# A change to a kernel

A Trainium2 kernel in raw Bass. Each change is traced through the code before it is run; then its result is given, and at the end why.

## The inputs

From the reference program:

~~~python
D_MODEL = 1024
BATCH = 1
SEQ = 256
DEPTH = 2
DEC_BATCH = 8
DEC_SEQ = 1
PAST_LEN = 2048
PAGE_SIZE = 128
GLA_HEADS = 4
GLA_DK = D_MODEL // 2 // GLA_HEADS
GLA_DV = D_MODEL // GLA_HEADS
GLA_RANK = 16
GLA_NORMALIZER = 16.0
GLA_CHUNK = 64
ATT_HEADS = 16
ATT_KV_HEADS = 4
ATT_DH = D_MODEL // ATT_HEADS
IDX_HEADS = 8
IDX_DH = 64
TOPK_MAX = 256
ATT_QBLK = 32
N_BUCKETS = 32
MAX_DISTANCE = 128
N_EXPERTS = 64
TOP_K = 8
N_GROUPS = 8
TOPK_GROUPS = 4
EXPERT_FF = 256
SHARED_FF = 256
ROUTE_SCALE = 2.5
MOE_BLK = 128
EPS = 1e-6
N_GLA_LAYERS = (DEPTH + 1) // 2
N_DSA_LAYERS = DEPTH // 2
kernel_name = 'gla_dsa_moe_hybrid_step'
~~~

The reference program's inputs, by name, type and shape:

~~~text
x_prompt: float32 [1, 256, 1024]
x_sample: float32 [8, 1, 1024]
c_prompt: float32 [1, 1024]
c_sample: float32 [8, 1024]
state_gla: float32 [1, 8, 4, 128, 256]
cache_k: float32 [1, 160, 128, 4, 64]
cache_v: float32 [1, 160, 128, 4, 64]
cache_idx_k: float32 [1, 160, 128, 64]
page_table: int32 [8, 16]
rel_bias: float32 [32, 16]
w_ada: float32 [2, 1024, 6144]
b_ada: float32 [2, 6144]
norm_mix: float32 [2, 1024]
norm_ffn: float32 [2, 1024]
norm_final: float32 [1024]
gla_w_in: float32 [1, 1024, 3088]
gla_w_g2: float32 [1, 16, 512]
gla_b_g2: float32 [1, 512]
gla_gnorm: float32 [1, 256]
gla_w_out: float32 [1, 1024, 1024]
dsa_w_in: float32 [1, 1024, 2120]
dsa_idx_ln_g: float32 [1, 64]
dsa_idx_ln_b: float32 [1, 64]
dsa_w_out: float32 [1, 1024, 1024]
moe_w_router: float32 [2, 1024, 64]
moe_router_bias: float32 [2, 64]
moe_w_gate: float32 [2, 64, 1024, 256]
moe_w_up: float32 [2, 64, 1024, 256]
moe_w_down: float32 [2, 64, 256, 1024]
shared_w_gate: float32 [2, 1024, 256]
shared_w_up: float32 [2, 1024, 256]
shared_w_down: float32 [2, 256, 1024]
~~~

## The kernel

This version passes the check below. Parts that the changes do not touch are left out, as marked.

~~~python
from contextlib import ExitStack
import math
import numpy as np
import concourse.bass as bass
from concourse import mybir
from concourse.bass import IndirectOffsetOnAxis, ds
F32 = mybir.dt.float32
BF16 = mybir.dt.bfloat16
I32 = mybir.dt.int32
U32 = mybir.dt.uint32
ALU = mybir.AluOpType
ACT = mybir.ActivationFunctionType
AX = mybir.AxisListType.X
P = 128
D = 1024
KT = D // P
SEQ, DEC = 256, 8
TOK = SEQ + DEC
# ... lines 19 to 21 left out
NE, TOPK, NG, TOPG, FF = 64, 8, 8, 4, 256
CAP = 64
NOV = 34
NB = NE + NOV
# ... lines 26 to 55 left out
def constants():
    c = {k: np.zeros((P, w), np.float32) for k, (_, w) in CONST.items()}
# ... lines 58 to 85 left out
for _name, _w in (("iota", 256), ("e8", 128), ("lb", 33), ("m0", 8), ("kslot", 2), ("left", 1), ("selfneg", 1), ("is15", 1),
                  ("par", 2), ("rbmask", 16), ("dist0", 1)):
# ... lines 88 to 92 left out
def dsa_constants():
    c = {k: np.zeros((P, w), np.float32) for k, (_, w) in DSAC.items()}
# ... lines 95 to 107 left out
    c["par"][:] = np.where(p // 16 % 2 == np.arange(2)[None, :], 0.0, 1e6)
# ... lines 109 to 118 left out
def build(nc, ins, outs):
    ctx = ExitStack()
    with ctx:
# ... lines 122 to 124 left out
        def S(name):
            if name not in sems:
                sems[name] = ctx.enter_context(nc.semaphore(name))
            return sems[name]
        class Chain:
            def __init__(self, eng, name):
                self.eng, self.sem, self.n, self.base = eng, S(name), 0, None
            def __call__(self, ins):
                ins.then_inc(self.sem, 1)
                self.n += 1
                self.eng.wait_ge(self.sem, self.n if self.base is None else self.base + self.n)
# ... lines 136 to 140 left out
        def wait_alone(eng, name, value):
            eng.wait_ge(name, value)
            eng.sem_inc(S("passed"), 1)
        PS = ctx.enter_context(nc.psum_tensor("PS", [P, 8, 512], F32))
# ... lines 145 to 162 left out
        AW = 17088
        arena = sb("arena", [P, AW])
        def carver(width=AW):
            at = [0]
            def take(*shape, dt=F32):
                n = int(np.prod(shape))
                words = n if dt != BF16 else (n + 1) // 2
                ap = arena[:, at[0]:at[0] + words]
# ... lines 171 to 183 left out
        dv = Chain(dve, "dve_chain")
# ... lines 185 to 200 left out
        prior = {}
        def plan(n, signals=True, at=None):
            got = []
            for i in range(n):
                s = W.slot() if at is None else at[i % len(at)]
# ... lines 206 to 244 left out
        for _ in range(3):
# ... lines 246 to 250 left out
        after = [(it_sh[0][0] + i) % WS for i in range(1, WS)]
# ... lines 252 to 267 left out
        tk = carver()
        xrow = tk(TT, D)
        crow = tk(D)
        crow2 = tk(D)
# ... lines 272 to 343 left out
        def pe_ada_rows(l, i, b=0):
            item = it_ada[l][i]
            s, _ = item
# ... lines 347 to 350 left out
            elif n >= 1:
                pe.wait_ge(S("mod_rows"), n)
            for t in range(3):
                for kk in range(2):
                    for g in range(4):
                        m = pe.matmul(PS[32 * g:32 * g + 32, b + t // 2, 256 * (t % 2):256 * (t % 2) + 256],
                                      cT[:, 2 * g + kk, :], wide(s)[:, 2 * g + kk, 256 * t:256 * t + 256],
                                      start=(kk == 0), stop=(kk == 1), skip_group_check=True)
# ... lines 359 to 390 left out
        norm_sq = arena[:, 0:KT * TOK].rearrange("p (k t) -> p k t", k=KT)
        XSQ = [0, 1, 9, 17, 25]
        def act_norm(n, sqbuf, b, between=None):
# ... lines 394 to 400 left out
            if between is not None:
# ... lines 402 to 409 left out
        def pe_norm_tile(n, k):
            pe.wait_ge(S("x_sq"), XSQ[n] + k + 1)
            m = pe.matmul(PS[:, 0, 0:TOK], K["ones1024"], norm_sq[:, k, :], start=(k == 0), stop=(k == KT - 1), skip_group_check=True)
# ... lines 413 to 418 left out
        def dve_mod_scale(l, part):
            modT = modT2[:, l]
            scale = modT[:, 24 * part + 8:24 * part + 16, :]
            v0 = (VROW["ffn"] if part else VROW["mix"]) + 8 * l
            dv(dve.tensor_scalar(modA[:], scale, 1.0, None, ALU.add))
            dv(dve.tensor_tensor(modA[:], modA[:], bc(vT[:, v0:v0 + 8], 2, 9), ALU.mult))
        def dve_modulate(l, part):
            shift = modT2[:, l, 24 * part:24 * part + 8, :]
            for k in range(KT):
                dve.tensor_scalar(hT[:, k, 0:SEQ], hT[:, k, 0:SEQ], modA[:, k, 0:1], shift[:, k, 0:1], ALU.mult, ALU.add)
            dv(dve.tensor_tensor(hT[:, :, SEQ:TOK], hT[:, :, SEQ:TOK], modA[:, :, 1:9], ALU.mult))
            dve.tensor_tensor(hT[:, :, SEQ:TOK], hT[:, :, SEQ:TOK], shift[:, :, 1:9], ALU.add).then_inc(S("h_ready"), 1)
        def dve_norm(n, l, part, b):
            dve_mod_scale(l, part)
            dve_rms(n)
            dve_modulate(l, part)
        def add_gated(k, src, modT, g0, tmp):
            dve.scalar_tensor_tensor(out=xT[:, k, 0:SEQ], in0=src[:, 0:SEQ], scalar=modT[:, g0 + k, 0:1],
                                     in1=xT[:, k, 0:SEQ], op0=ALU.mult, op1=ALU.add)
            dv(dve.tensor_tensor(tmp, src[:, SEQ:TOK], modT[:, g0 + k, 1:9], ALU.mult))
            dv(dve.tensor_tensor(xT[:, k, SEQ:TOK], xT[:, k, SEQ:TOK], tmp, ALU.add))
        tk = carver()
        pT = tk(24, TOK)
        qe, ke, qb, cL, kd, dL = (tk(GH, SEQ) for _ in range(6))
# ... lines 443 to 451 left out
        kmask = arena[:, kd0:kd0 + 2048].rearrange("p (b j n) -> p b j n", b=DEC, j=2)
        qm = rstd[:, 0:256].rearrange("p (h b c) -> p h b c", h=GH, c=DEC)
        on = [hT.rearrange("p k t -> p (k t)")[:, D * T:D * T + (D if T < 2 else GDV)] for T in range(TT)]
        oms, ors = modA[:, 0, :], modA[:, 1, :]
        lg0 = kd0 + 2048 + 2048
        Lg = arena[:, lg0:lg0 + GH * TOK].rearrange("p (h t) -> p h t", h=GH)
        spare = arena[:, 16064:17088]
# ... lines 459 to 462 left out
        sbuf = [arena[:, o:o + 1024].rearrange("p (h v) -> p h v", h=GH) for o in (0, 1024, 8 * TOK, 8 * TOK + 1024, 6336 + 1024, 12480, 13504, 14528)]
# ... lines 464 to 475 left out
        def pe_gla():
# ... lines 477 to 486 left out
            for m_ in range(24):
# ... lines 488 to 492 left out
                elif m_ == 16:
                    pe.wait_ge(S("proj_dve"), 16)
                elif m_ >= 18:
# ... lines 496 to 523 left out
        def pe_gla_core(step):
# ... lines 525 to 529 left out
            elif step == 1:
# ... lines 531 to 535 left out
            elif step == 2:
# ... lines 537 to 541 left out
            elif step == 3:
                pe.wait_ge(S("gla_dve"), GD["v_tok"] + 2)
                for h in range(GH):
                    q = slice(64 * (h % 2), 64 * (h % 2) + DEC)
                    pe.matmul(PS[q, 4, (h // 2) * P:(h // 2 + 1) * P], pT[:, 4 + h, SEQ:TOK], K["ident"], start=True, stop=True)
                    for v in range(2):
                        m = pe.matmul(PS[q, 5, (h // 2) * GDV + v * P:(h // 2) * GDV + (v + 1) * P], pT[:, 8 + 2 * h + v, SEQ:TOK], K["ident"], start=True, stop=True)
                m.then_inc(S("gla_pe"), 1)
            elif step == 4:
                pe.wait_ge(S("gla_dve"), GD["kmask"] + 1)
                pe_updates(0)
            elif step == 5:
                pe_within(0)
            elif step == 6:
                pe_across(1)
            elif step == 7:
                pe_updates(1)
        def pe_updates(T):
            if T:
                pe.wait_ge(S("state"), 2 * T)
            for h in range(GH):
                for o in range(2):
                    r = slice(CH * o, CH * o + CH)
# ... lines 565 to 567 left out
        def pe_within(T):
            if T:
                pe.wait_ge(S("on_ready"), 1)
            for h in range(GH):
                m = pe.matmul(PS[:, 6 + h // 2, (h % 2) * GDV:(h % 2 + 1) * GDV], attS[:, T, h, :], vtok[:, T, h * GDV:(h + 1) * GDV],
                              start=(h % 2 == 0), stop=False, skip_group_check=True)
        def pe_across(c):
            pe.wait_ge(S("state"), c)
            q = slice(CH * (c % 2), CH * (c % 2) + CH)
            for h in range(GH):
                m = pe.matmul(PS[q, 6 + h // 2, (h % 2) * GDV:(h % 2 + 1) * GDV], qb[:, h, c * CH:(c + 1) * CH], Sst[(c - 1) % 2][:, h, :],
                              start=False, stop=True, skip_group_check=True)
            m.then_inc(S("across"), 1)
        def pe_gla_rest():
# ... lines 582 to 586 left out
            for h in range(GH):
                pe.matmul(PS[32 * h:32 * h + 32, 0, 0:GDV], K["expand"][64:P, 0:32], cst[64:P, 0:GDV], start=True, stop=False, skip_group_check=True)
# ... lines 589 to 607 left out
        def pe_outer(b):
            if b >= 2:
                pe.wait_ge(S("sstate"), b - 1)
            for j in range(2):
                for o in range(2):
                    r = slice(64 * o, 64 * o + DEC)
                    m = pe.matmul(PS[:, 2 + 2 * (b % 2) + o, j * GDV:(j + 1) * GDV], kmask[r, b, j, :], vv[r, j, :], start=True, stop=True)
            m.then_inc(S("outer"), 1)
        def pe_sample_o(b):
            pe.wait_ge(S("sstate"), b + 1)
            for h in range(GH):
                m = pe.matmul(PS[32 * h:32 * h + DEC, 0, 0:GDV], qm[:, h, b, :], sbuf[b % NS][:, h, :], start=False, stop=(b == DEC - 1),
                              skip_group_check=True)
# ... lines 621 to 657 left out
        def dve_gla():
# ... lines 659 to 661 left out
            for m_ in range(16):
# ... lines 663 to 673 left out
                if m_ == 5:
                    dve.wait_ge(S("softplus"), 1)
                    for h in range(GH):
                        dv(dve.tensor_tensor_scan(cL[:, h, :], K["scanm"], Lg[:, h, 0:SEQ], 0.0, ALU.mult, ALU.add))
                    c4 = cL.rearrange("p h (c t) -> p (h c) t", t=CH)
                    d4 = dL.rearrange("p h (c t) -> p (h c) t", t=CH)
                    dve.tensor_tensor(d4, c4, c4[:, :, 31:32].broadcast_to([P, GH * 4, CH]), ALU.subtract).then_inc(S("gla_dve"), 1)
                if m_ == 9:
                    dve.wait_ge(S("exps"), 2)
                    dve.tensor_tensor(d4, c4, c4[:, :, 63:64].broadcast_to([P, GH * 4, CH]), ALU.subtract).then_inc(S("gla_dve"), 1)
                if m_ == 12:
                    dve.wait_ge(S("proj_dve"), 8)
                    dve.wait_ge(S("exps"), 4)
                    q4, k4 = pT[:, 0:4, 0:SEQ], pT[:, 4:8, 0:SEQ]
# ... lines 688 to 693 left out
            for b in range(DEC):
                ins_ = dve.tensor_copy(qm[:, :, b, b], pT[:, 0:4, SEQ + b])
# ... lines 696 to 707 left out
            for o in range(2):
                r = slice(64 * o, 64 * o + DEC)
                dve.tensor_copy(vv[r], PS[r, 5, :].rearrange("p (j v) -> p j v", j=2))
            for o in range(2):
                r = slice(64 * o, 64 * o + DEC)
# ... lines 713 to 736 left out
            for v in range(2):
                ins_ = dve.tensor_tensor(oT[:, v::2, SEQ:TOK], PS[:, 1, v * P:(v + 1) * P].rearrange("p (h x) -> p h x", h=GH)[:, :, 0:DEC],
                                         pT[:, 16 + v:24:2, SEQ:TOK], ALU.mult)
# ... lines 740 to 775 left out
        def act_gla():
# ... lines 777 to 784 left out
            act.activation(eg, Lg[:, :, SEQ:TOK], ACT.Exp, scale=-1 / 16)
# ... lines 786 to 810 left out
        def pool_gla():
            pool.wait_ge(S("gla_dve"), GD["kmask"] + 1)
            for b in range(4):
                pool.dma_start(sbuf[b], ins["state_gla"][0, b].rearrange("h d v -> d h v")).then_inc(S(f"sstate_in{b}"), 16)
            pool.wait_ge(S("proj_act"), 8)
            for v in range(2):
                ins_ = pool.tensor_scalar(pT[:, 16 + v:24:2, :], pT[:, 16 + v:24:2, :], vT[:, 40 + v:41 + v], None, ALU.mult)
            ins_.then_inc(S("r_scaled"), 1)
            pool.wait_ge(S("state"), 4)
            pool.wait_ge(S("across"), 3)
            for b in range(4, DEC):
                pool.dma_start(sbuf[b], ins["state_gla"][0, b].rearrange("h d v -> d h v")).then_inc(S(f"sstate_in{b}"), 16)
            pool.dma_start(outs["gla_p"][0, 0].rearrange("h d v -> d h v"), Sst[1]).then_inc(S("out_pool"), 16)
            for b in range(DEC):
                store_state(b)
            pool.wait_ge(S("sstate_out"), 16 * DEC)
        def store_state(b):
            pool.wait_ge(S("sstate"), b + 1)
            pool.dma_start(outs["gla_s"][0, b].rearrange("h d v -> d h v"), sbuf[b % NS]).then_inc(S("sstate_out"), 16)
        tk = carver()
        tk.at[0] = KT * TOK
        sgS, hsS = tk(2, TOK), tk(2, TOK)
        xg = [tk(D) for _ in range(2)]
        xgT = [tk(KT, P) for _ in range(2)]
        hrow = arena[:, tk.at[0]:tk.at[0] + TT * D].rearrange("p (t n) -> p t n", t=TT)
        ysb = [tk(D) for _ in range(2)]
# ... lines 837 to 843 stand in the diff
        gm = tk(24, 8)
        Mf, Wt = tk(TT, NE), tk(TT, NE)
        gs, rank = tk(24), tk(24)
        top8 = tk(TT, 8)
        wsum = tk(TT)
        Mb = tk(TT, NE, dt=BF16)
        Qall, Rall, Rres = tk(TT, NB), tk(TT, NB), tk(TT, NB)
        MV = tk(NB, TT, 5, dt=BF16)
        QT, RT = tk(TT, P), tk(TT, P)
        cnt, nch, base, ovt = tk(1), tk(1), tk(1), tk(4)
        OV, OVb, OVc = tk(NOV), tk(NOV), tk(NOV)
        Lp = tk(NB // 2, 5)
        LW = tk(NB // 2, 2)
        t1, t2, t3 = (tk(NB // 2) for _ in range(3))
        gidx = tk(NB // 2 + 3).bitcast(I32)
        gi = tk(2).bitcast(I32)
# ... lines 860 to 865 stand in the diff
        rb = mrow[:, 512:512 + NE]
        hrow_d = [nc.dram_tensor(f"h_rows{l}", (TOK, D), F32, kind="Internal").ap() for l in range(2)]
        PER = dict(route_w=32, logits=1, hrow_T=3, hrow_sb=3, route_exp=1, sh_gu=1, mask=1, place=1,
                   sh_h=1, nch=1, base=1, places=1, QR_T=1, OV=1,
                   over_T=1, sh_silu=1, hrow_out=48, acc=1, lists=7, sel=7, sel_used=7, sh_acc=1)
        PER["route_pe"], PER["route_dve"] = 10, 6
        RP = {'logits': 0, 'hrow_T0': 1, 'e_T': 2, 'hrow_T1': 3, 'hrow_T2': 4, 'place': 5, 'sh_gu': 6, 'base': 7, 'QR_T': 8, 'over_T': 9}
        RD = {'e': 0, 'mask': 1, 'places': 2, 'nch': 3, 'sh_h': 4, 'OV': 5}
        def M(l, name):
            return S(f"{name}_{l}")
        def expert_w(l, e):
            wg, wu, wd = (ins[f"moe_w_{x}"][l][e] if isinstance(e, int) else ins[f"moe_w_{x}"][l][ds(e, 1)].rearrange("a k n -> (a k) n")
                          for x in ("gate", "up", "down"))
            return [wg.rearrange("(p k) n -> p (k n)", k=KT), wu.rearrange("(p k) n -> p (k n)", k=KT),
                    wd.rearrange("(k p) n -> p k n", p=P)]
        def load_expert(s, e, l, sem):
            for t, src in enumerate(expert_w(l, e)):
                dst = ring[:, s, t, :]
                if t == 2:
                    dst = dst.rearrange("p (k n) -> p k n", k=2)
                sp.dma_start(dst, src).then_inc(sem, 16)
        def sp_router(l):
            if l:
                sp.wait_ge(S("mix_in"), 2)
            else:
                sp.wait_ge(S("mod_fold"), 8)
# ... lines 892 to 901 left out
        def sp_experts(l):
# ... lines 903 to 908 left out
            n2 = sp.value_load(npr[0:1, 0:1], min_val=1, max_val=NOV // 2)
            with sp.Fori(0, n2) as i:
                later = (i + 31) >> 5
                for u in range(2):
                    e = sp.value_load(eid[0:1, ds(i * 2 + u, 1)], min_val=0, max_val=NE - 1)
                    sp.wait_ge(M(l, "y"), later * 2 + i * 2 + (NE - WS + u + 1))
                    load_expert(it_ex[l][u][0], e, l, M(l, f"over_loaded{u}"))
            sp.wait_ge(M(l, "y"), n2 * 2 + NE)
# ... lines 917 to 920 left out
        def pe_route(l):
# ... lines 922 to 976 left out
            pe.matmul(PS[:, 4, 256:466].rearrange("p (a n) -> p a n", a=2), K["ident"], hT[:, 0:2, TOK:TOK + 105], start=True, stop=True, skip_group_check=True)
            for kk in range(2):
                for T in range(2):
                    for j in range(2):
                        pe.matmul(PS[:, 2 * T + j, :], hsS[:, kk, T * P:(T + 1) * P], wd2[:, kk, 512 * j:512 * j + 512],
                                  start=(kk == 0), stop=(kk == 1), skip_group_check=True)
                for j in range(4):
                    m = pe.matmul(PS[32 * j:32 * j + DEC, 4, 0:256], hsS[:, kk, SEQ:TOK], wd2[:, kk, 256 * j:256 * j + 256],
                                  start=(kk == 0), stop=(kk == 1), skip_group_check=True)
# ... lines 986 to 992 left out
                m = pe.matmul(PS[:, 5, T * NOV:(T + 1) * NOV], QT[0:NE, T, :], OV[0:NE, :], start=True, stop=False)
                m = pe.matmul(PS[:, 5, T * NOV:(T + 1) * NOV], K["ones1024"][0:NE, :], OVc[0:NE, :], start=False, stop=True)
                m = pe.matmul(PS[:, 5, 128 + T * NOV:128 + (T + 1) * NOV], RT[0:NE, T, :], OV[0:NE, :], start=True, stop=True)
            m = pe.matmul(PS[0:1, 5, 256:256 + NOV], K["pcol"][0:NE, :], OV[0:NE, :], start=True, stop=True)
            m = pe.matmul(PS[0:1, 5, 304:305], K["ones"][0:NE, :], nch[0:NE, :], start=True, stop=True)
            m.then_inc(S("route_pe"), 1)
            pe.wait_ge(S("over_sb"), l + 1)
            pe_lists(l, 3)
        def list_at(i):
            return PS[:, 4, 70 * i - 24:70 * i + 46] if i >= 4 else PS[:, (3, 7, 6, 5)[i], 0:70]
        def pe_lists(l, i):
            pe.wait_ge(S("sel"), PER["sel"] * l + i + 1)
            if i >= 5:
                pe.wait_ge(S("lists"), PER["lists"] * l + i)
            for m2 in range(7 * i, 7 * i + 7):
                for T in range(TT):
                    m = pe.matmul(list_at(i)[:, 10 * (m2 - 7 * i):10 * (m2 - 7 * i) + 10].rearrange("p (b c) -> p b c", c=5), Sel[:, T, m2 - 7 * i, :],
                                  MV[:, 2 * m2:2 * m2 + 2, T, :], start=(T == 0 and i < 4), stop=(T == TT - 1), skip_group_check=True)
            m.then_inc(S("sel_used"), 1)
        def pe_turn_half(l, m, src, nth, half):
            if half == 0:
                wait_alone(pe, M(l, f"gathered{src}"), nth * 16 + 16)
            else:
                pe.wait_ge(M(l, "xgT"), m * 2 + 1)
            xv = xg[src].rearrange("t (p k) -> t k p", k=KT)
# ... lines 1018 to 1041 stand in the diff
            b = u % 2
            par = 1 if over else u // 2
            last = None if isinstance(h2, int) and h2 == 0 else h2 - 1
            def add(*chunks):
                if last is not None:
                    pe_add_pair(l, last, 1 if over else 1 - par, chunks)
            if b == 0:
                pe.wait_ge(M(l, "xgT"), h2 * 2 + 2)
            wait_alone(pe, wsem, wval)
            gu = ring[:, s, 0:2, :].rearrange("p g (k n) -> p g k n", k=KT)
            rows = xgT[0 if over else par]
            for k in range(KT):
                for half in range(2):
# ... lines 1055 to 1075 stand in the diff
            if not isinstance(n, int) or n >= 1:
                pe.wait_ge(M(l, "ysb"), n)
            for kk in range(2):
                for j in range(2):
# ... lines 1080 to 1086 stand in the diff
        apart = 1
        def main_and_overflow(eng, l, body, between=None):
            for i in range(apart):
                for u in range(WS):
                    body(i, i * WS + u, i * 2 + u // 2, u, False)
            if between is not None:
                between()
            with eng.Fori(apart, NE // WS) as i:
                for u in range(WS):
                    body(i, i * WS + u, i * 2 + u // 2, u, False)
            eng.wait_ge(S("lists"), PER["lists"] * l + 7)
            n2 = eng.value_load(npr[0:1, 0:1], min_val=1, max_val=NOV // 2)
            with eng.Fori(0, n2) as i:
                for u in range(2):
                    body(i, i * 2 + (NE + u), i + NE // 2, u, True)
            return n2
        def pe_experts(l):
            pe.wait_ge(S("lists"), PER["lists"] * l + 4)
            def body(i, n, h2, u, over):
                s, first = it_ex[l][u]
                if over:
                    pe_body(l, i, n, h2, u, s, M(l, f"over_loaded{u}"), i * 48 + 48, over)
                else:
                    pe_body(l, i, n, h2, u, s, S(f"slot_loaded{s}"), i * 48 + 48 * first, over)
                if isinstance(n, int) and n < 3:
                    pe_lists(l, n + 4)
            pe_turn_half(l, 0, 0, 0, 0)
            pe_turn_half(l, 0, 0, 0, 1)
# ... lines 1115 to 1124 stand in the diff
                m = pe.transpose(PS[:, k // 4, P * (k % 4):P * (k % 4) + P], ysb[0][:, k * P:(k + 1) * P], K["ident"])
                if k % 4 == 3:
                    m.then_inc(S("acc_T"), 1)
            pe.wait_ge(S("acc_row1"), 2 * l + 1)
            for k in range(KT):
                q = slice(32 * (k // 2), 32 * (k // 2) + DEC)
                m = pe.transpose(PS[:, 4 + k // 2, DEC * (k % 2):DEC * (k % 2) + DEC], accS[q, P * (k % 2):P * (k % 2) + P], K["ident"][q, q])
            m.then_inc(S("acc_T"), 1)
            pe.wait_ge(S("acc_row1"), 2 * l + 2)
            for k in range(KT):
                m = pe.transpose(PS[:, 2 + k // 4, P * (k % 4):P * (k % 4) + P], ysb[1][:, k * P:(k + 1) * P], K["ident"])
                if k % 4 == 3:
                    m.then_inc(S("acc_T"), 1)
        def dve_split(b0, b1):
            part = lambda c: MV[:, b0:b1, :, c].rearrange("p b t -> p t b")
            dv(dve.tensor_copy(part(2), Rall[:, :, b0:b1]))
            dv(dve.tensor_tensor(Rres[:, :, b0:b1], Rall[:, :, b0:b1], part(2), ALU.subtract))
            dv(dve.tensor_copy(part(3), Rres[:, :, b0:b1]))
            dv(dve.tensor_tensor(Rres[:, :, b0:b1], Rres[:, :, b0:b1], part(3), ALU.subtract))
            dv(dve.tensor_copy(part(4), Rres[:, :, b0:b1]))
        def dve_route(l):
            for b in range(2):
                dve.memset(xg[b], 0.0)
            dve.memset(gidx, 0)
            dve.tensor_tensor_scan(iot, K["ones"].broadcast_to([P, TOK]), K["ones"].broadcast_to([P, TOK]), -1.0, ALU.mult, ALU.add)
            dve.tensor_copy(MV[:, :, :, 0], bc(K["pcol"].broadcast_to([P, TT]), 1, NB))
# ... lines 1151 to 1165 left out
            dv(dve.tensor_tensor(v4(c2), bc(g3, 2, 8), bc(g3, 3, 8), ALU.is_equal))
# ... lines 1167 to 1177 left out
            dv(dve.tensor_scalar(Mf, rep, GONE, None, ALU.is_equal))
# ... lines 1179 to 1201 left out
            dv(dve.tensor_scalar(OVb[0:NE, :], K["iota"][0:NE, :], base[0:NE, :], None, ALU.subtract))
# ... lines 1203 to 1216 left out
            dve.tensor_copy(Qall[:, :, NE:NB], PS[:, 5, 0:TT * NOV].rearrange("p (t e) -> p t e", e=NOV))
            dve.tensor_copy(Rall[:, :, NE:NB], PS[:, 5, 128:128 + TT * NOV].rearrange("p (t e) -> p t e", e=NOV))
            dve.tensor_copy(eid[0:1, :], PS[0:1, 5, 256:256 + NOV])
            dv(dve.tensor_scalar(nprf[0:1, :], PS[0:1, 5, 304:305], 0.5, 0.25, ALU.mult, ALU.add))
            dve.tensor_scalar(npr[0:1, :], nprf[0:1, :], 1.0, None, ALU.max).then_inc(S("over_sb"), 1)
            dve_split(NE, NB)
            dve_sel(l, 3)
            dve_list(l, 3)
        def dve_sel(l, i):
            if i:
                dve.wait_ge(S("sel_used"), PER["sel_used"] * l + i)
            for T in range(TT):
                ins_ = dve.tensor_tensor(Sel[:, T].rearrange("p m (b s) -> p (m b) s", b=2), bc(slotB[:], 1, 14),
                                         bc(Qall[:, T, 14 * i:14 * i + 14], 2, CAP), ALU.is_equal)
            ins_.then_inc(S("sel"), 1)
        def dve_list(l, i):
            dve.wait_ge(S("sel_used"), PER["sel_used"] * l + i + 1)
            g = slice(7 * i, 7 * i + 7)
            for b in range(2):
                q = slice(CAP * b, CAP * b + CAP)
                ins_ = dve.tensor_copy(Lp[q, g], list_at(i)[q].rearrange("p (m b c) -> p b m c", b=2, c=5)[:, b])
            dv(ins_)
            dve.scalar_tensor_tensor(out=t1[:, g], in0=Lp[:, g, 1], scalar=128.0, in1=Lp[:, g, 0], op0=ALU.mult, op1=ALU.add)
            dve.tensor_scalar(t3[:, g], Lp[:, g, 1], 0.5, float(OOB), ALU.is_lt, ALU.mult)
            dv(dve.tensor_tensor(t2[:, g], Lp[:, g, 2], Lp[:, g, 3], ALU.add))
            dve.tensor_scalar(LW[:, g, 0], t1[:, g], -128.0, None, ALU.add)
# ... lines 1243 to 1264 stand in the diff
            dve.wait_ge(S("acc"), 3 * l + 1)
            dve.tensor_copy(accS, PS[0:104, 4, 0:256]).then_inc(S("acc_row1"), 1)
            dve.wait_ge(S("acc"), 3 * l + 3)
            dve.tensor_copy(ysb[1].rearrange("p (b n) -> p b n", b=2), PS[:, 2:4, :]).then_inc(S("acc_row1"), 1)
            turned = lambda T, k: PS[:, 2 * T + k // 4, P * (k % 4):P * (k % 4) + P]
            for k in range(KT):
                if k % 4 == 0:
                    dve.wait_ge(S("acc_T"), 5 * l + (k // 4 + 1))
                dve.scalar_tensor_tensor(out=xT[:, k, 0:P], in0=turned(0, k), scalar=modT2[:, l, 40 + k, 0:1], in1=xT[:, k, 0:P], op0=ALU.mult, op1=ALU.add)
            dve.wait_ge(S("acc_T"), 5 * l + 3)
            for j in range(4):
                ins_ = dve.tensor_tensor(mix8[:, 2 * j:2 * j + 2, :], PS[:, 4 + j, 0:2 * DEC].rearrange("p (k t) -> p k t", t=DEC),
                                         modT2[:, l, 40 + 2 * j:42 + 2 * j, 1:9], ALU.mult)
            dv(ins_)
            dve.tensor_tensor(xT[:, :, SEQ:TOK], xT[:, :, SEQ:TOK], mix8, ALU.add)
            for k in range(KT):
                if k % 4 == 0:
                    dve.wait_ge(S("acc_T"), 5 * l + (k // 4 + 4))
                dve.scalar_tensor_tensor(out=xT[:, k, P:SEQ], in0=turned(1, k), scalar=modT2[:, l, 40 + k, 0:1],
                                         in1=xT[:, k, P:SEQ], op0=ALU.mult, op1=ALU.add).then_inc(S("ffn_added"), 1)
            dve.wait_ge(S("ffn_added"), KT * (l + 1))
            dve.sem_inc(S("x_new"), 1)
        def act_combine(l):
            act.wait_ge(S("acc"), 3 * l + 2)
            act.copy(ysb[0].rearrange("p (b n) -> p b n", b=2), PS[:, 0:2, :]).then_inc(S("acc_row0"), 1)
        def act_route(l):
            act.copy(eT[0:NE, TOK:TP], hT[0:NE, 0, TOK:TP])
            route_pe(act, l, "logits")
            act.activation(eT[0:NE, 0:TOK], PS[0:NE, 0, 0:TOK], ACT.Exp, scale=-1.0).then_inc(S("route_exp"), 1)
            for T in range(TT):
                n = P if T < 2 else DEC
                route_pe(act, l, f"hrow_T{T}")
                act.copy(hrow[0:n, T, :], PS[0:n, 1 + 2 * T:3 + 2 * T, :].rearrange("p b n -> p (b n)")).then_inc(S("hrow_sb"), 1)
                act.wait_ge(S("hrow_sb"), PER["hrow_sb"] * l + (T + 1))
                act.dma_start(hrow_d[l][T * P:T * P + n, :], hrow[0:n, T, :]).then_inc(S("hrow_out"), 16)
            route_pe(act, l, "sh_gu")
            act.activation(sgS, PS[:, 4:6, 0:TOK], ACT.Silu).then_inc(S("sh_silu"), 1)
        def act_experts(l):
            def body(i, n, h2, u, over):
                b = u % 2
                par = 1 if over else u // 2
                into = 0 if over else 1 - par
                act.wait_ge(M(l, "gu"), n + 1)
                act.activation(sg[b], PS[:, 5, 0:P], ACT.Silu).then_inc(M(l, "sg"), 1)
                act.wait_ge(M(l, "th"), n + 1)
                act.copy(hTt[b], PS[:, 5, 256:384]).then_inc(M(l, "hT"), 1)
                turns = b == int(over)
# ... lines 1312 to 1318 stand in the diff
                act.copy(ysb[par][q, 512:D], PS[CAP:P, 7, :]).then_inc(M(l, "ysb"), 1)
                if turns:
                    evict_half(h2 + 1, into, 1)
            def evict_half(m, into, half):
                act.wait_ge(M(l, "tx"), m * 2 + (half + 1))
                act.copy(xgT[into][:, 4 * half:4 * half + 4, :].rearrange("p k c -> p (k c)"), bank(6)).then_inc(M(l, "xgT"), 1)
            evict_half(0, 0, 0)
            evict_half(0, 0, 1)
            main_and_overflow(act, l, body)
        def pool_experts(l):
            def all_lists():
                pool.wait_ge(S("lists"), PER["lists"] * l + 7)
            pool.wait_ge(S("lists"), PER["lists"] * l + 1)
            pool.wait_ge(S("hrow_out"), PER["hrow_out"] * l + 48)
            def gather(m, into):
                pool.tensor_copy(gi[:, into:into + 1], gidx[:, ds(m, 1)]).then_inc(M(l, "gi"), 1)
                wait_alone(pool, M(l, "gi"), m + 1)
                pool.indirect_dma_start(out=xg[into], out_offset=None, in_=hrow_d[l],
                                        in_offset=IndirectOffsetOnAxis(ap=gi[:, into:into + 1], axis=0), bounds_check=TOK - 1, oob_is_err=False).then_inc(M(l, f"gathered{into}"), 16)
            gather(0, 0)
            gather(1, 1)
            def body(i, n, h2, u, over):
                if u % 2 == 0:
                    wait_alone(pool, M(l, "tx"), h2 * 2 + (4 if over else 2))
                    gather(h2 + 2, 1 if over else u // 2)
            n2 = main_and_overflow(pool, l, body, all_lists)
            wait_alone(pool, M(l, "y"), n2 * 2 + NE)
        bias_d = nc.dram_tensor("bias_rows", (AH, 384), F32, kind="Internal").ap()
        ohb = arena[:, 12480:12864]
        relb = arena[:, 12864:12880]
        brw = arena[0:AH, 12880:12880 + 384]
# ... lines 1350 to 1362 left out
        tk = carver()
# ... lines 1364 to 1430 left out
        DVE_STEP = steps("ki_sq", "ki_ln", "Qidx", "B", "S", "gteq", "oh", "idx", "oht", "Qs", "snmax", "sprob",
# ... lines 1432 to 1462 left out
        def pool_keys():
            rows = ins["cache_idx_k"][0].rearrange("a (r t) d -> (a r) (t d)", t=16)
            pool.wait_ge(S("setup_taken"), 2)
            for b in range(DEC):
                if b == 6:
                    pool.wait_ge(S("x_new"), 3)
                pool.indirect_dma_start(out=raw[b // 2][:, b % 2, :], out_offset=None, in_=rows,
                                        in_offset=IndirectOffsetOnAxis(ap=prow[:, b:b + 1], axis=0)).then_inc(S("keys_in"), 16)
        def pool_weigh():
            for h in range(IH):
# ... lines 1473 to 1475 left out
                for T in range(2):
                    c = slice(P * T, P * T + P * (T + 1))
# ... lines 1478 to 1485 left out
        def pool_rows():
            rows = [ins[n][0].rearrange("a t h d -> (a t) (h d)") for n in ("cache_k", "cache_v")]
# ... lines 1488 to 1490 left out
            for dst, src, name in ((Kg, rows[0], "kg_in"), (Vg, rows[1], "vg_in")):
# ... lines 1492 to 1502 left out
        def pe_tile(j):
# ... lines 1504 to 1510 left out
            elif j >= 9:
                pe.wait_ge(S("dproj_act"), j - 4)
            w = wide_a(s) if it == 0 else wide(s)
            for k in range(KT):
                if kind in ("q", "ki"):
                    for r in range(2):
                        c0 = 512 if kind == "ki" else 256 * r + 64 * g
                        m = pe.matmul(PS[64 * r:64 * r + 64, tile_bank(j), 0:TOK], w[:, k, c0:c0 + 64],
                                      hT[:, k, 0:TOK], start=(k == 0), stop=(k == KT - 1), skip_group_check=True)
                    continue
# ... lines 1521 to 1526 left out
        def pe_dsa():
# ... lines 1528 to 1538 left out
            for r in range(2):
                q = slice(64 * r, 64 * r + 64)
                for o in range(2):
                    m = pe.matmul(PS[64 * o:64 * o + 64, 6 + r, 0:32], K["ident"][q, q], qiT[q, :, SEQ:TOK], start=True, stop=True)
# ... lines 1543 to 1548 left out
            pe.matmul(PS[:, 4, 16:24], DC["e8"][0:IH, :], wiT[0:IH, SEQ:TOK], start=True, stop=True).then_inc(S("dsa_pe"), 1)
            dve_at(pe, "B")
            pe.wait_ge(S("keys_in"), 16 * DEC)
            def turn_keys(c):
                for u in range(4):
                    for t in range(4):
                        for o in range(2):
                            m = pe.matmul(PS[64 * o:64 * o + 64, 4 + u, t * P:(t + 1) * P], raw[u][:, o, 256 * c + 64 * t:256 * c + 64 * t + 64], K["ident"], start=(t == 0), stop=True, skip_group_check=True)
                m.then_inc(S("keys_T"), 1)
            def score_keys(c):
                for u in range(4):
                    m = pe.matmul(PS[32 * u:32 * u + 32, c, :], Qidx[:, u, :], KTc[c % 2][:, u, :], start=True, stop=True, skip_group_check=True)
# ... lines 1561 to 1568 left out
            for u in range(4):
                m = pe.matmul(PS[32 * u:32 * u + 32, 4, 0:1], Qidx[:, u, :], kin2[:, u:u + 1], start=True, stop=True, skip_group_check=True)
# ... lines 1571 to 1573 left out
            for h in range(IH):
                if h >= 4:
                    pe.wait_ge(S("relu"), h - 3)
                elif h == 0:
                    pe.wait_ge(S("krelu"), 5)
                r = slice(64 * (h % 2), 64 * (h % 2) + 64)
# ... lines 1580 to 1596 left out
            for i in range(2):
                pe.transpose(PS[0:DEC, 7, P * i:P * i + P], kT[:, i, SEQ:TOK], K["ident"])
                pe.transpose(PS[0:DEC, 7, 256 + P * i:256 + P * i + P], vTt[:, i, SEQ:TOK], K["ident"])
            pe.transpose(PS[0:DEC, 6, 128:192], kiT[0:64, SEQ:TOK], K["ident"][0:64, 0:64]).then_inc(S("dsa_pe"), 1)
# ... lines 1601 to 1603 left out
            dve_at(pe, "oh")
            pe.wait_ge(S("kv_tok"), 1)
            for h in range(2):
                for b in range(DEC):
                    q = slice(32 * (b // 2), 32 * (b // 2) + 32)
# ... lines 1609 to 1611 left out
            for it in range(9):
                T, kv = it // 4, it % 4
                if it < 8:
                    if it >= 1:
                        pe.wait_ge(S("logit_sb"), it)
                    r = slice(64 * (kv % 2), 64 * (kv % 2) + 64)
                    for g in range(4):
                        pe.matmul(PS[:, g // 2, 256 * (g % 2):256 * (g % 2) + P * (T + 1)], qT[r, (kv // 2) * 4 + g, T * P:(T + 1) * P],
                                  kT[r, kv // 2, 0:P * (T + 1)], start=(g % 2 == 0), stop=False, skip_group_check=True)
                    if it == 0:
                        pe.wait_ge(S("Mb"), 64)
                    for b in range(2):
                        m = pe.matmul(PS[:, b, :].rearrange("p (g n) -> p g n", g=2)[:, :, 0:P * (T + 1)], K["rev"],
                                      Mb_[:, 4 * kv + 2 * b:4 * kv + 2 * b + 2, 256 - P * (T + 1):256], start=False, stop=True, skip_group_check=True)
# ... lines 1626 to 1661 left out
            for b in range(DEC):
# ... lines 1663 to 1665 left out
                for Pq in range(2):
                    pe.matmul(PS[:, 0, 0:256], Qs[:, Pq, b * P:(b + 1) * P], KTs[b % 4][:, Pq, :], start=(b == 0 and Pq == 0), stop=False, skip_group_check=True)
                    m = pe.matmul(PS[:, 0, 256:257], Qs[:, Pq, b * P:(b + 1) * P], kT[:, Pq, SEQ + b:SEQ + b + 1], start=False, stop=False, skip_group_check=True)
                m.then_inc(S("klogit"), 1)
            for g in range(2):
                for h in range(2):
                    pe.matmul(PS[:, 0, P * h:P * h + P], RB[:, g, :], OHb[:, h, g, :], start=False, stop=False, skip_group_check=True)
                pe.matmul(PS[:, 0, 256:257], RB[:, g, :], DC["dist0"], start=False, stop=False, skip_group_check=True)
            pe.matmul(PS[:, 0, 255:257], K["m16"], selm, start=False, stop=True, skip_group_check=True).then_inc(S("dsa_pe"), 1)
# ... lines 1675 to 1684 left out
            for b in range(DEC):
                pe.matmul(sums(b), Pn[0:DEC, AH * b:AH * (b + 1)], v8[0:DEC, :], start=(b < 4), stop=False, skip_group_check=True)
            pe.wait_ge(S("pt_sb"), 1)
            pe.wait_ge(S("vg_in"), 16 * 16)
            for h in range(2):
                for b in range(DEC):
                    m = pe.matmul(sums(b), PT[:, h, AH * b:AH * (b + 1)], Vg[:, h, b, :], start=False, stop=(h == 1), skip_group_check=True)
# ... lines 1692 to 1700 left out
        def dve_dsa():
# ... lines 1702 to 1708 left out
            dv(dve.tensor_tensor(kiT, kiT, PS[:, 5, 0:TOK], ALU.subtract))
# ... lines 1710 to 1720 left out
            for o in range(2):
                q = slice(64 * o, 64 * o + 64)
                for r in range(2):
                    ins_ = dve.tensor_copy(Qidx[q, :, 8 * o + r:8 * o + 8:2], PS[q, 6 + r, 0:32].rearrange("p (i u s) -> p s u i", i=4, s=2)[:, o])
                dve.tensor_copy(kin2[q, :], kiT[q, SEQ:TOK].rearrange("p (u s) -> p u s", s=2)[:, :, o])
# ... lines 1726 to 1761 left out
            dve.tensor_scalar(eq_, Sc, ubitsf, None, ALU.is_equal, ALU.add, accum_out=gteq[:, 1:2]).then_inc(S("dsa_dve"), 1)
# ... lines 1763 to 1767 left out
            dve.tensor_tensor(low[:, 1:2], low[:, 0:1], pre[:, 1:2], ALU.subtract)
# ... lines 1769 to 1778 left out
            dv(dve.tensor_scalar(first2, DC["par"], low[:, 2:3], None, ALU.add))
            dv(dve.scalar_tensor_tensor(out=selm[:, 1:2], in0=DC["is15"], scalar=NEG, in1=selm[:, 0:1], op0=ALU.mult, op1=ALU.subtract))
# ... lines 1781 to 1792 left out
            dv(dve.tensor_tensor(left, left, pos, ALU.subtract))
# ... lines 1794 to 1824 left out
            dve.tensor_tensor(OHt.rearrange("p h b n -> p (h b) n"), GE[:, :, 0:32], GE[:, :, 1:33], ALU.subtract).then_inc(S("dsa_dve"), 1)
            dve.tensor_tensor(RB.rearrange("p g (b h) -> p (g b) h", h=AH), bc(relb4, 1, 16), bc(DC["rbmask"], 2, AH), ALU.mult)
            dv(dve.memset(Qs, 0.0))
            for Pq in range(2):
                for r in range(2):
                    q = slice(64 * r, 64 * r + 64)
                    dst = Qs[q, Pq, :].rearrange("p (b x) -> p b x", x=144)[:, :, (2 * Pq + r) * 4:(2 * Pq + r) * 4 + 4]
                    ins_ = dve.tensor_copy(dst, qT[q, 4 * Pq:4 * Pq + 4, SEQ:TOK].rearrange("p g b -> p b g"))
# ... lines 1833 to 1844 left out
            for kv in range(KVH):
                for g in range(4):
                    q = slice(32 * g, 32 * g + AH)
# ... lines 1848 to 1857 left out
            for r in range(2):
                q = slice(64 * r, 64 * r + 64)
                ins_ = dve.tensor_copy(oT[q, :, SEQ:TOK], PS[q, 0, 0:256].rearrange("p (b h) -> p h b", h=32)[:, r:AH:2, :])
# ... lines 1861 to 1929 left out
        fin = arena[:, 2112:2112 + KT * TOK].rearrange("p (k t) -> p k t", k=KT)
        orow = [arena[:, 4400 + D * i:4400 + D * (i + 1)] for i in range(3)]
        def dve_final():
# ... lines 1933 to 1937 left out
            for T in range(TT):
                n = P if T < 2 else DEC
                dve.wait_ge(S("dsa_pe"), PE_STEP[f"rows{T}"])
# ... lines 1941 to 1957 left out
        def _(sp_):
# ... lines 1959 to 1975 left out
        def _(pe_):
# ... lines 1977 to 1994 left out
        def _(dve_):
# ... lines 1996 to 2020 left out
        def _(act_):
# ... lines 2022 to 2038 left out
        def _(pool_):
# ... lines 2040 to 2051 left out
_OUTS = [("y_p", (1, SEQ, D)), ("y_s", (DEC, 1, D)), ("gla_p", (1, 1, GH, GDK, GDV)), ("gla_s", (1, DEC, GH, GDK, GDV)),
         ("k_p", (1, 1, SEQ, KVH, DH)), ("v_p", (1, 1, SEQ, KVH, DH)), ("ki_p", (1, 1, SEQ, IDH)),
         ("k_s", (1, DEC, 1, KVH, DH)), ("v_s", (1, DEC, 1, KVH, DH)), ("ki_s", (1, DEC, 1, IDH))]
def kernel(**inputs):
# ... lines 2056 to 2061 left out
    for name in _INS:
        a = _np.ascontiguousarray(inputs[name])
        arrays[f"in_{name}"] = a
        ins[name] = nc.dram_tensor(f"in_{name}", a.shape, _mybir.dt.from_np(a.dtype), kind="ExternalInput").ap()
    arrays["in_consts"] = constants()
    ins["consts"] = nc.dram_tensor("in_consts", (P, NCONST), F32, kind="ExternalInput").ap()
    arrays["in_dsac"] = dsa_constants()
    ins["dsac"] = nc.dram_tensor("in_dsac", (P, NDSAC), F32, kind="ExternalInput").ap()
    arrays["in_dsai"] = dsa_digits()
    ins["dsai"] = nc.dram_tensor("in_dsai", (P, NDSAI), I32, kind="ExternalInput").ap()
    arrays["in_onehot"] = distance_onehot()
    ins["onehot"] = nc.dram_tensor("in_onehot", (32, 384), F32, kind="ExternalInput").ap()
# ... lines 2074 to 2077 left out
    return tuple(r.results[0][f"out_{name}"] for name, _ in _OUTS)
~~~

## The check

Each version is built for the chip and then run in the instruction-level simulator with its race detector on. The run must end, and the outputs must be finite and agree with the reference within bounds. A version can fail by a data race, a semaphore race, a deadlock, NaN or inf, wrong values, a read of memory that it has not written, or a refusal by the build. The simulator fills memory that was never written with NaN and refuses most reads of bytes that still belong to an earlier tile. The race detector takes semaphore waits and drains, with what follows from them, as order. Queue order serves between TensorE's matmuls and transposes, except in the row-tile case below; on another engine it does not order a compute instruction's write after an earlier compute instruction's read, whatever the distance. It also counts as data races, when nothing orders them, two engines on one PSUM bank and 32-partition quadrant, reads included; two matmuls from different row tiles of one tiling mode into one bank and quadrant; and two Pool instructions in which different Q7 cores both read or both write the same 16 partitions, the cores being counted from each operand's start partition. A wait on an engine's compute instruction covers its earlier compute instructions. Most reads of SBUF or PSUM bytes last written under another tensor's name are refused, padding included.

## Change 1, to the kernel above

~~~diff
--- before.py
+++ after.py
@@ -837,7 +837,9 @@
         sg = [tk(P) for _ in range(2)]
         hm = [tk(P) for _ in range(2)]
         hTt = [tk(P) for _ in range(2)]
-        OH = [tk(TOK) for _ in range(2)]
+        OH = [tk(TOK, dt=BF16) for _ in range(2)]
+        OHw = tk(TOK)
+        yw = arena[:, 0:3 * D // 2].bitcast(BF16).rearrange("p (c n) -> p c n", c=3)
         iot = tk(TOK)
         Sel = arena[:, tk.at[0]:tk.at[0] + 1344].bitcast(BF16).rearrange("p (t m n) -> p t m n", t=TT, m=7)
         s_, sel, c1, c2, msk, rep = (tk(TT, NE) for _ in range(6))
@@ -860,6 +862,7 @@
         eid, npr = tk(NOV).bitcast(I32), tk(1).bitcast(I32)
         nprf = tk(1)
         mix8 = tk(KT, DEC)
+        wv = tk(2)
         eT = arena[:, 0:TP]
         accS = xgT[0].rearrange("p k c -> p (k c)")[0:104, 0:256]
         wr = mrow[:, 0:KT * NE].rearrange("p (k e) -> p k e", k=KT)
@@ -1018,24 +1021,27 @@
             for k in range(4):
                 ins_ = pe.transpose(PS[:, 6, k * P:(k + 1) * P], xv[:, 4 * half + k, :], K["ident"])
             ins_.then_inc(M(l, "tx"), 1)
-        def pe_add(par, parts):
+        def pe_add(oh, rows, parts):
             for c in parts:
-                if c < 4:
-                    T, j = c // 2, c % 2
-                    ins_ = pe.matmul(PS[:, c, :], OH[par][:, T * P:(T + 1) * P], ysb[par][:, 512 * j:512 * j + 512],
-                                     start=False, stop=True, skip_group_check=True)
-                else:
+                T, j = c // 2, c % 2
+                for y in rows:
+                    if c < 4:
+                        ins_ = pe.matmul(PS[:, c, :], oh[:, T * P:(T + 1) * P], y[:, 512 * j:512 * j + 512],
+                                         start=False, stop=True, skip_group_check=True)
+                        continue
                     for j in range(4):
-                        ins_ = pe.matmul(PS[32 * j:32 * j + DEC, 4, 0:256], OH[par][:, SEQ:TOK], ysb[par][:, 256 * j:256 * j + 256],
+                        ins_ = pe.matmul(PS[32 * j:32 * j + DEC, 4, 0:256], oh[:, SEQ:TOK], y[:, 256 * j:256 * j + 256],
                                          start=False, stop=True, skip_group_check=True)
             return ins_
         def pe_add_pair(l, m, par, parts):
             if 0 in parts:
-                wait_alone(pe, M(l, "ysb"), m * 2 + 2)
                 pe.wait_ge(M(l, "oh"), m + 1)
+                wait_alone(pe, M(l, "split"), m * 2 + 1)
+            elif 1 in parts:
+                wait_alone(pe, M(l, "split"), m * 2 + 2)
             if 4 in parts and isinstance(m, int) and m == 0:
                 pe.wait_ge(S("lists"), PER["lists"] * l + 7)
-            ins_ = pe_add(par, parts)
+            ins_ = pe_add(OH[par], [yw[:, c, :] for c in range(3)], parts)
             if 4 in parts:
                 ins_.then_inc(M(l, "added"), 1)
         def pe_body(l, i, n, h2, u, s, wsem, wval, over):
@@ -1055,21 +1061,16 @@
                     m = pe.matmul(PS[64 * half:64 * half + 64, 5, 0:256].rearrange("p (g n) -> p g n", g=2), rows[:, k, CAP * b:CAP * b + CAP],
                                   gu[:, :, k, half * P:(half + 1) * P], start=(k == 0), stop=(k == KT - 1), skip_group_check=True)
             m.then_inc(M(l, "gu"), 1)
-            if over:
-                if b == 0:
-                    add(0, 1)
-            elif b == 0:
-                add(0, 1)
-            else:
-                add(2, 3)
+            if not over and b == 0:
+                pe_turn_half(l, h2 + 1, 1 - par, i + par, 0)
+            elif not over:
+                add(1, 3)
             pe.wait_ge(M(l, "hm"), n + 1)
             pe.transpose(PS[:, 5, 256:384], hm[b], K["ident"]).then_inc(M(l, "th"), 1)
-            if over and b == 0:
-                add(2, 3, 4)
-            elif over:
+            if over and b == 1:
                 pe_turn_half(l, h2 + 1, 1, i + NE // 4, 0)
             elif b == 0:
-                pe_turn_half(l, h2 + 1, 1 - par, i + par, 0)
+                add(0, 2)
             else:
                 add(4)
             pe.wait_ge(M(l, "hT"), n + 1)
@@ -1080,7 +1081,9 @@
                     m = pe.matmul(PS[64 * j:64 * j + 64, 7, :], hTt[b][:, kk * CAP:(kk + 1) * CAP],
                                   ring[:, s, 2, kk * D + 512 * j:kk * D + 512 * j + 512], start=(kk == 0), stop=(kk == 1), skip_group_check=True)
             m.then_inc(M(l, "y"), 1)
-            if over and b == 1:
+            if over and b == 0:
+                add(1, 3, 4)
+            elif over:
                 pe_turn_half(l, h2 + 1, 1, i + NE // 4, 1)
             elif not over and b == 0:
                 pe_turn_half(l, h2 + 1, 1 - par, i + par, 1)
@@ -1115,10 +1118,10 @@
             n2 = main_and_overflow(pe, l, body)
             pe.wait_ge(M(l, "xgT"), n2 * 2 + (NE + 2))
             wait_alone(pe, M(l, "ysb"), n2 * 2 + NE)
-            pe.wait_ge(M(l, "oh"), n2 + NE // 2)
-            pe_add(1, (4,)).then_inc(S("acc"), 1)
-            pe_add(1, (0, 1)).then_inc(S("acc"), 1)
-            pe_add(1, (2, 3)).then_inc(S("acc"), 1)
+            pe.wait_ge(S("oh_last"), l + 1)
+            pe_add(OHw, [ysb[1]], (4,)).then_inc(S("acc"), 1)
+            pe_add(OHw, [ysb[1]], (0, 1)).then_inc(S("acc"), 1)
+            pe_add(OHw, [ysb[1]], (2, 3)).then_inc(S("acc"), 1)
         def pe_combine(l):
             pe.wait_ge(S("acc_row0"), l + 1)
             for k in range(KT):
@@ -1243,22 +1246,41 @@
             dve.tensor_tensor(LW[:, g, 1], t2[:, g], Lp[:, g, 4], ALU.add)
             dve.scalar_tensor_tensor(out=gidx[:, g], in0=t1[:, g], scalar=-128.0, in1=t3[:, g],
                                      op0=ALU.add, op1=ALU.add).then_inc(S("lists"), 1)
+        def dve_rows(l, par, m, j):
+            q = slice(512 * j, 512 * j + 512)
+            if j == 0:
+                wait_alone(dve, M(l, "ysb"), m * 2 + 2)
+                if not isinstance(m, int) or m >= 1:
+                    dve.wait_ge(M(l, "added"), m)
+            dv(dve.tensor_scalar(yw[:, 0, q], ysb[par][:, q], wv[:, par:par + 1], None, ALU.mult))
+            dv(dve.scalar_tensor_tensor(out=ysb[par][:, q], in0=ysb[par][:, q], scalar=wv[:, par:par + 1], in1=yw[:, 0, q], op0=ALU.mult, op1=ALU.subtract))
+            dv(dve.tensor_copy(yw[:, 1, q], ysb[par][:, q]))
+            dve.tensor_tensor(yw[:, 2, q], ysb[par][:, q], yw[:, 1, q], ALU.subtract).then_inc(M(l, "split"), 1)
         def dve_experts(l):
             def body(i, n, h2, u, over):
                 b = u % 2
                 par = 1 if over else u // 2
+                last = None if b or isinstance(h2, int) and h2 == 0 else h2 - 1
+                if last is not None:
+                    dve_rows(l, 1 if over else 1 - par, last, 0)
                 dve.wait_ge(M(l, "sg"), n + 1)
                 dve.tensor_tensor(hm[b], sg[b], PS[:, 5, P:2 * P], ALU.mult).then_inc(M(l, "hm"), 1)
                 if b == 0:
+                    if over:
+                        dve_rows(l, 1, last, 1)
                     if not isinstance(h2, int) or h2 >= 2:
                         wait_alone(dve, M(l, "added"), h2 if over else h2 - 1)
-                    dve.tensor_scalar(OH[par], iot, LW[:, ds(h2, 1), 0], LW[:, ds(h2, 1), 1], ALU.is_equal, ALU.mult).then_inc(M(l, "oh"), 1)
+                    dve.tensor_copy(wv[:, par:par + 1], LW[:, ds(h2, 1), 1])
+                    dve.tensor_scalar(OH[par], iot, LW[:, ds(h2, 1), 0], None, ALU.is_equal).then_inc(M(l, "oh"), 1)
+                    if last is not None and not over:
+                        dve_rows(l, 1 - par, last, 1)
                 if isinstance(n, int):
                     if n > 0:
                         dve_list(l, n + 3)
                     if n < 3:
                         dve_sel(l, n + 4)
             n2 = main_and_overflow(dve, l, body)
+            dve.tensor_scalar(OHw, iot, LW[:, ds(n2 + (NE // 2 - 1), 1), 0], LW[:, ds(n2 + (NE // 2 - 1), 1), 1], ALU.is_equal, ALU.mult).then_inc(S("oh_last"), 1)
             dve.wait_ge(M(l, "gathered0"), (NE // 4 + 1) * 16)
             dve.wait_ge(M(l, "gathered1"), n2 * 16 + (NE // 4 + 1) * 16)
         def dve_combine(l):
@@ -1312,7 +1334,7 @@
                 if turns:
                     evict_half(h2 + 1, into, 0)
                 if b == 0 and (not isinstance(h2, int) or h2 >= 2):
-                    act.wait_ge(M(l, "added"), h2 if over else h2 - 1)
+                    act.wait_ge(M(l, "split"), h2 * 2 if over else h2 * 2 - 2)
                 act.wait_ge(M(l, "y"), n + 1)
                 q = slice(CAP * b, CAP * b + CAP)
                 act.copy(ysb[par][q, 0:512], PS[0:CAP, 7, :])
~~~

### Trace

1. The hunks in order.
- Allocation: `OH` becomes bf16, and `OHw` (264 words) and `yw` (words 0 to 1535 of `arena`, viewed as bf16 [P,3,1024]) appear.
- `wv = tk(2)` is added after `mix8`.
- `pe_add` takes a one-hot and a list of row tensors; `pe_add_pair` waits on `oh` and `split` in place of `ysb`.
- `pe_body`: the turn half on bank 6 moves before the `hm` wait. The adds become (0,2), (1,3) and (4), or (0,2) and (1,3,4) in overflow.
- `pe_experts` tail: uses `OHw` and `ysb[1]` after `oh_last`.
- `dve_rows` is new: four DVE instructions per half, three of them through `dv`, the fourth incrementing `split`. `dve_experts` calls it, writes `wv`, and builds `OHw` at the end.
- `act_experts`: waits on `split` in place of `added` before overwriting `ysb`.

2. Space and overlap. The carve starts at 2112: `sgS`,`hsS` to 3168, `xg` to 5216, `xgT` to 7264, `ysb` to 9312, `sg`/`hm`/`hTt` to 10080. `OH` is now 2 × 132 words, to 10344; `OHw` ends at 10608, where `iot` began before too. The bf16 saving is exactly `OHw`, so nothing after it moves. `wv` adds two words near 15910 of 17088. `hrow` covers 7264 to 10336 and touches `OH` only, as before. This closes.

3. `yw` lies over `eT`. Do late readers of `eT` remain? Its printed writer is ACT in `act_route`; its readers are in left-out route lines. The first write to `yw` is in the body h2=1, after lists and sel, which come from the routing result. Where the early `raw` gathers land is left out too, so no finding rests on it.

4. Operands. `OH` is 0/1 in bf16, exact. `yw[0]` is bf16(w·y), `ysb` becomes w·y − `yw[0]`, and `yw[1]` and `yw[2]` carry the rest. Both matmul operands are bf16 and PSUM is fp32. The last pair keeps fp32 `OHw` with the weight in it and unscaled `ysb[1]`. All are DVE SBUF operands with [P,1] scalars, so they are legal.

5. PE/DVE/ACT waits, main trip with h2=5, last=4. DVE runs `dve_rows(...,4,0)`: it waits `ysb` ≥ 10 and `added` ≥ 4. Pairs 0 to 3 are added by the end of PE's body h2=4, so both arrive. `split` reaches 9, then `hm`. PE after `th` waits `oh` ≥ 5, raised in DVE body h2=4, and `split` ≥ 9. DVE then waits `added` ≥ 4, writes `OH[par]`, and raises `split` to 10; PE at u odd waits 10. ACT before overwriting `ysb[par]` waits `split` ≥ 8, meaning pairs 0 to 3. No cycle appears.

6. First overflow trip: h2=32, last=31, par=1. DVE rows j=0, `hm`, rows j=1 give `split`=64. PE adds (0,2) after `th`, then (1,3,4) after `y`; ACT waits `split` ≥ 64 before writing `ysb[1]`. DVE waits `added` ≥ 32 before `OH[1]`. PE's `y` needs `th` and `hT`, neither needing `OH`. This also closes, and the final pair n2+31 is the one `OHw` indexes.

7. Bank 6: the earlier turn half writes bank 6 after `xgT` ≥ h2*2+2, which ACT raises after evicting the earlier half. Bank 4: for m=0 the wait for lists 7 still stands before add(4), and DVE's `dve_list` for n=3 precedes any later body. Closed.

8. `wv`: written in body h2 at b=0, read by rows in body h2+1. The `hm` of b=1 is a later DVE instruction; PE waits on it, ACT's `ysb` follows, and DVE waits `ysb`. The order follows.

9. The order inside `dve_rows`. `dv(dve.tensor_scalar(yw[:, 0, q], ...))` writes `yw[:,0,q]`; the next instruction reads it as `in1` and rewrites `ysb`; the next reads `ysb`; the fourth reads `ysb` and `yw[:,1,q]`. The Trainium skill (VectorE) states that the DRAIN does not make a same-engine read-after-write safe, so only the `dv` waits order these. Do these waits hold inside `Fori`?

10. `Chain.__call__` does `ins.then_inc(self.sem, 1)`, `self.n += 1` and `self.eng.wait_ge(self.sem, self.n if self.base is None else self.base + self.n)`. `n` is a Python counter, advanced when the code is traced. `main_and_overflow` traces the loop body once under `with eng.Fori(apart, NE // WS) as i:`. WS is left out, but `u // 2` as slot parity and `i * 2 + u // 2` give WS=4, so i runs 1 to 15. Before the change, `body` reached `dv` only through `dve_list`, guarded by `isinstance(n, int)`, so never inside `Fori`.

11. The count. The body traced under `eng.Fori(apart, NE // WS)` has b=0 at u=0 and u=2, with two `dve_rows` calls each and three `dv` each: 12 increments. Let the counter be N at the loop. Trip i=1 waits N+1 to N+12 as the semaphore reaches them: right. Trip i=2 starts with the semaphore already at N+12 and its waits are again N+1 to N+12. All pass at once. The `tensor_scalar` write of `yw[:,0,0:512]` and the following read then have nothing between them; likewise `ysb` and `yw[:,1]`.

12. Could `base` save it? Lines 136 to 140 may hold a method that sets `base`, but neither `body`, `dve_rows` nor `main_and_overflow`, all printed, sets it to anything depending on `i`. A fixed `base` would go stale in the same way. The other waits do not help: `ysb` and `added` stand before the first of the four, and `split` is raised only after the last.

13. Afterwards the semaphore is ahead of `n` by 12 × 14 plus the overflow trips, so later `dv` waits, such as those in `dve_combine`, are passed early as well. That is a second consequence, met later.

14. Weighing. The handshakes between engines close, and space and operand types close. The stale chain waits occur on every schedule from trip i=2 of the layer 0 main loop. They leave DVE read-after-write on `yw` and `ysb` unordered. The increments and waits are all on DVE itself, so no rival increment is involved. No wait hangs, since every value is already exceeded. The forecast is a data race, reported before any value is compared.

Verdict before the run: it fails with a data race (chance of passing: 8 in 100).

### Result

The version failed with a data race.

~~~text
RaceCondition: Single-core race (core 0)
READ(arena) without proper synchronization with prior op WRITE(arena) which is DVE instruction #406, but this READ is only synchronized with DVE instructions through #405.
Prior Instruction I-5007 : DVE TensorScalarPtr wait:S[added_0]>=R[DVE_tmp_4998] out=[dt.bfloat16@arena_set:[[34176, 128], [1, 512]]] in=[dt.float32@arena_set+8288:[[17088, 128], [1, 512]], dt.float32@arena_set+15910:[[17088, 128], [1, 1]]] op0=AluOpType.mult reverse0=False op1=AluOpType.bypass reverse1=False apply_transpose=False is_tensor_scalar_addr=False is_scalar_tensor_tensor=False is_tensor_tensor_scan=False negate_second_output=False  update:S[dve_chain]++1
Current Instruction I-5009 : DVE TensorScalarPtr wait:S[dve_chain]>=106 out=[dt.float32@arena_set+8288:[[17088, 128], [1, 512]]] in=[dt.float32@arena_set+8288:[[17088, 128], [1, 512]], dt.float32@arena_set+15910:[[17088, 128], [1, 1]], dt.bfloat16@arena_set:[[34176, 128], [1, 512]]] op0=AluOpType.mult reverse0=False op1=AluOpType.subtract reverse1=False apply_transpose=False is_tensor_scalar_addr=False is_scalar_tensor_tensor=True is_tensor_tensor_scan=False negate_second_output=False  update:S[dve_chain]++1
~~~

## Trying a fix

Steps 10 and 11 of the trace found this fault: I-5009 reads `yw[:, 0, q]`, written by I-5007, behind the fixed wait `dve_chain`>=106, stale inside `Fori`. The repair needs, three times per half, a completion wait whose count follows the pair `m` or an explicit drain, and a `dve_chain` that stays in step for later code.

~~~diff
--- before.py
+++ after.py
@@ -1253,7 +1253,10 @@
                 if not isinstance(m, int) or m >= 1:
                     dve.wait_ge(M(l, "added"), m)
-            dv(dve.tensor_scalar(yw[:, 0, q], ysb[par][:, q], wv[:, par:par + 1], None, ALU.mult))
-            dv(dve.scalar_tensor_tensor(out=ysb[par][:, q], in0=ysb[par][:, q], scalar=wv[:, par:par + 1], in1=yw[:, 0, q], op0=ALU.mult, op1=ALU.subtract))
-            dv(dve.tensor_copy(yw[:, 1, q], ysb[par][:, q]))
+            def step(ins_, k):
+                ins_.then_inc(M(l, "row_step"), 1)
+                dve.wait_ge(M(l, "row_step"), m * 6 + (3 * j + k))
+            step(dve.tensor_scalar(yw[:, 0, q], ysb[par][:, q], wv[:, par:par + 1], None, ALU.mult), 1)
+            step(dve.scalar_tensor_tensor(out=ysb[par][:, q], in0=ysb[par][:, q], scalar=wv[:, par:par + 1], in1=yw[:, 0, q], op0=ALU.mult, op1=ALU.subtract), 2)
+            step(dve.tensor_copy(yw[:, 1, q], ysb[par][:, q]), 3)
             dve.tensor_tensor(yw[:, 2, q], ysb[par][:, q], yw[:, 1, q], ALU.subtract).then_inc(M(l, "split"), 1)
         def dve_experts(l):
~~~

Each pair makes six `row_step` increments, three per half, so `m * 6 + (3 * j + k)` names exactly the instruction just issued, in the static, main and overflow bodies. `dve_chain` is no longer raised in a loop. Two semaphores and more register-valued waits are new; the left-out parts may leave little room for either. A race in `wv` or over the reused `arena` words could still show, but the printed handshakes close, so a pass is likelier. Chance of passing: 77 in 100.

The patched version passed the check.

The run confirms that `row_step` waits whose counts follow `m` order the three hand-overs in each half, for this check's inputs; the patched version was not run on a chip. The patch cures the fault: it puts the waits where the change had them, and gives up no overlap or part of the change. It costs two semaphores, one per layer. `dve_list` may keep `dv`, since `isinstance(n, int)` keeps it outside `Fori`.

## Why change 1 failed

The rule comes from the code: `Chain.__call__` waits on a Python count fixed at tracing, while the semaphore rises on each trip of `eng.Fori`. Before the change, `isinstance(n, int)` kept every `dv` of `body` outside the loop.

A chip may be at risk too: the VectorE page of the Trainium skill reports stale same-engine reads with no semaphore between, for a `[P, 1]` scalar operand and a tile's tail, not this read of a whole 512-element half.

The trace in hindsight. Steps 10 and 11 decided it; the 12 increments per trip and the reused constants recount correctly. Step 2 is false in "touches `OH` only": 7264 to 10336 also covers `ysb`, `sg`, `hm` and `hTt`. Nothing in the verdict hangs on that.

Step 12 rested partly on left-out lines about `base`; the literal 106 in the message settles that the wait is a constant. Step 10 inferred WS=4 from the index arithmetic, soundly. Step 3's open doubt about `yw` over `eT`, and the handshakes of steps 5 to 8, are settled in the simulator, for the inputs run, by the patched version, which keeps them.

Step 13's second consequence is absent from the patched version, because `dve_rows` no longer uses `dv`.

To carry over. When a change puts a helper that waits on a trace-time counter into a body traced once under a runtime loop, compare its wait values on the second trip with the semaphore's value then. A VectorE read-after-write inside such a loop needs an order that holds on every trip: a wait value that moves with the loop index gives it, and so does a drain between the two instructions.
